# A change to a kernel

A Trainium2 kernel in raw Bass. Each change is traced through the code before it is run; then its result is given, and at the end why.

## The inputs

From the reference program:

~~~python
D_MODEL = 1024
BATCH = 1
SEQ = 256
DEPTH = 2
N_A = DEPTH // 2
N_B = DEPTH - N_A
N_DENSE = (DEPTH + 1) // 2
N_MOE = DEPTH // 2
GLA_HEADS = 4
GLA_DK = D_MODEL // 2 // GLA_HEADS
GLA_DV = D_MODEL // GLA_HEADS
GLA_QK = GLA_HEADS * GLA_DK
GLA_V = GLA_HEADS * GLA_DV
GLA_GATE_RANK = 16
GLA_GATE_NORM = 16.0
GLA_CHUNK = 64
GLA_IN = 2 * GLA_QK + GLA_V + GLA_GATE_RANK + GLA_V
SB_HEADS = 8
SB_HEAD_DIM = D_MODEL // SB_HEADS
SB_BLOCK = 128
FFN_DIM = 2816
N_EXPERTS = 8
TOP_K = 2
EXPERT_DIM = 3584
RMS_EPS = 1e-6
CTX_LEN = 256
GRID_W = 64
N_EVEN = (DEPTH + 1) // 2
N_ODD = DEPTH // 2
A_GROUPS = 4
A_GROUP_DIM = 128
A_WIDTH = A_GROUPS * A_GROUP_DIM
A_CHUNK = 128
B_HEADS = 4
B_HEAD_DIM = 128
B_WIDTH = B_HEADS * B_HEAD_DIM
B_CONV = 3
GDN_CHUNK = 64
AB_SPLITS = (A_WIDTH, 2 * A_WIDTH, 2 * A_WIDTH + 3 * B_WIDTH, 2 * A_WIDTH + 4 * B_WIDTH,
             2 * A_WIDTH + 4 * B_WIDTH + 2 * B_HEADS)
AB_IN = 2 * A_WIDTH + 4 * B_WIDTH + 4 * B_HEADS
C_HEADS = 8
def setup_inputs(seed=0):
    out = dict(first_inputs(seed))
    for name, value in second_inputs(seed + 1).items():
        if name != "x":
            out[name + "_2"] = value
    return out
def setup_inputs(seed=0):
    import zlib
    import numpy as np
    out = dict(_drawn_inputs(seed))
    spreads = {}
    factors = {'ada_b_2': 2.747,
     'norm1_g_2': 4.412,
     'norm2_g_2': 3.21,
     'a_ln_g_2': 8.0,
     'a_ln_b_2': 24.552,
     'b_norm_g_2': 8.0,
     'mla_q_norm_g_2': 8.0,
     'mla_kv_norm_g_2': 8.0,
     'final_g_2': 8.034}
    for name, (base, spread) in spreads.items():
        noise = np.random.default_rng([zlib.crc32(name.encode()), seed]).standard_normal(out[name].shape)
        drawn = base * np.exp(spread * noise) if base else spread * noise
        out[name] = __import__('jax').numpy.asarray(drawn.astype(out[name].dtype))
    for name, factor in factors.items():
        out[name] = (out[name] * factor).astype(out[name].dtype)
    return out
~~~

## The kernel

This version passes the check below. Parts that the changes do not touch are left out, as marked.

~~~python
from contextlib import ExitStack
import numpy as np
import concourse.bass as bass
from concourse import mybir
F32 = mybir.dt.float32
U32 = mybir.dt.uint32
ALU = mybir.AluOpType
ACT = mybir.ActivationFunctionType
AXX = mybir.AxisListType.X
P = 128
D = 1024
KT = D // P
SEQ = 256
TT = SEQ // P
TILE = 2048
RING = 7
CHUNK = 64
H1, DV1 = 4, 256
SBH = 8
EXPERTS = 8
F_MOE = 3584 // P
TILES = 547
# ... lines 23 to 29 stand in the diff
BANKS_PLAIN = [0, 1, 2, 3, 0, 1, 2]
BANKS_CONV = [0, 1, 2, 0, 1, 2, 1]
def since(pattern, s):
    n = len(pattern)
    return next(d for d in range(1, n + 1) if pattern[(s - d) % n] == pattern[s])
class Done:
    def __init__(self, sem, chain):
        self.sem, self.n, self.chain = sem, 0, chain
    def by(self, ins):
        ins.then_inc(self.sem, 1)
        self.n += 1
        self.chain[-1][self] = self.n
        return self.n
def build(nc, stream, params, where, out):
    order = []
    n_tiles = stream.shape[0]
    width = params.shape[1]
    with ExitStack() as ctx:
        def sb(name, shape, dt=F32):
            return ctx.enter_context(nc.sbuf_tensor(name, shape, dt))
        def sem(name):
            return ctx.enter_context(nc.semaphore(name))
        ring = sb("ring", [P, RING, TILE])
        par = sb("par", [P, width])
        h = sb("h", [P, TT, D])
        cx = sb("cx", [P, TT, D])
        hT = sb("hT", [P, KT, 2 * SEQ])
        ARENA = 19968
        arena = sb("arena", [P, ARENA])
        ada = sb("ada", [P, 2, 48, 2])
        small = sb("small", [P, 512])
        ps = ctx.enter_context(nc.psum_tensor("ps", [P, 8, 512], F32))
        landed = [sem(f"landed{i}") for i in range(RING)]
        params_in = sem("params_in")
        rest_in = sem("rest_in")
        x_in = sem("x_in")
        stored = sem("stored")
        chain = [{}]
        tile_used = Done(sem("tile_used"), chain)
        pe_done = Done(sem("pe_done"), chain)
        act_done = Done(sem("act_done"), chain)
# ... lines 71 to 73 left out
        def after_all(eng):
            for d in everyone:
                n = d.n if len(chain) == 1 else chain[-1].get(d, 0)
                if n and not (len(chain) > 1 and eng.engine == nc.tensor.engine and d in (tile_used, pe_done)):
                    eng.wait_ge(d.sem, n)
# ... lines 79 to 87 left out
        def link(eng, done, ins):
            eng.wait_ge(done.sem, done.by(ins))
# ... lines 90 to 93 left out
        def reset(at=0):
            cur[0] = at
        def take(*shape):
            n = int(np.prod(shape))
            assert cur[0] + n <= ARENA, (cur[0], n)
# ... lines 99 to 105 left out
        ident, ones = c("ident"), c("ones")
        block = ctx.enter_context(nc.Block())
        @block.sync
        def _(sp):
            first = where["first"]
            sp.dma_start(par[:, 0:first], params[:, 0:first]).then_inc(params_in, 16)
            for t in range(RING):
                sp.dma_start(ring[:, t, :], stream[t]).then_inc(landed[t], 16)
# ... lines 114 to 116 left out
        def load_turns(sp, first, end):
            with sp.Fori(first, end) as turn:
                for s in range(RING):
                    sp.wait_ge(tile_used.sem, turn * RING + (s - RING + 1))
                    sp.dma_start(ring[:, s, :], stream[turn * RING + s]).then_inc(landed[s], 16)
        def weights(pe, kind=None):
# ... lines 123 to 125 left out
            pe.wait_ge(landed[t % RING], 16 * (t // RING + 1))
            return ring[:, t % RING, :]
# ... lines 128 to 148 left out
        def token_rows(banks, src, tok0, ktiles, cols=512, kper=4, kind=None):
            @block.tensor
            def _(pe):
                claim(pe, *banks)
                for t0 in range(0, ktiles, kper):
                    w = weights(pe, kind).rearrange("p (k n) -> p k n", k=kper)
                    for n, b in enumerate(banks):
# ... lines 156 to 164 left out
        def norm_T_steps(x, outs, tok0, scratch, bank0=0, at=0, keep=False):
            for t in range(TT):
                @block.scalar
                def _(act):
                    after_all(act)
                    link(act, act_done, nc.scalar.activation(scratch[:, t, :], x[:, t, :], ACT.Square,
                                                             accum_out=small[:, at + t:at + t + 1]))
            yield
            @block.vector
            def _(dve):
                dve.wait_ge(act_done.sem, act_done.n)
                link(dve, dve_done, nc.vector.tensor_scalar(small[:, at + 2:at + 4], small[:, at:at + 2], 1.0 / D, EPS,
                                                            ALU.mult, ALU.add))
            @block.gpsimd
            def _(pool):
                pool.wait_ge(dve_done.sem, dve_done.n)
                inverse_root(pool, small[:, at + 4:at + 6], small[:, at + 2:at + 4])
            yield
            for t in range(TT):
                @block.vector
                def _(dve):
                    dve.wait_ge(pool_done.sem, pool_done.n)
                    o, i_ = (scratch[:, t, :], x[:, t, :]) if keep else (scratch[:, t, 0:P], ident)
                    link(dve, dve_done, nc.vector.tensor_scalar(o, i_, small[:, at + 4 + t:at + 5 + t], None,
                                                                ALU.mult))
                for q in range(2):
                    b = bank0 + (2 * t + q) % 3
                    @block.tensor
                    def _(pe):
                        claim(pe, b)
                        pe.wait_ge(dve_done.sem, dve_done.n)
                        for j in range(4):
                            cols = slice((4 * q + j) * P, (4 * q + j + 1) * P)
                            o = ps[:, b, j * P:j * P + P]
                            if keep:
                                last = nc.tensor.transpose(o, scratch[:, t, cols], ident)
# ... lines 201 to 203 left out
                for q in range(2):
                    b = bank0 + (2 * t + q) % 3
                    @(block.vector, block.scalar)[q]
                    def _(eng):
                        eng.wait_ge(pe_done.sem, pe_done.n - 1 + q)
# ... lines 209 to 234 left out
        SQUARES, SPREADS, ROOTS = 128, 136, 140
        def wait_marks(eng, marks):
            for d, n in marks:
                eng.wait_ge(d.sem, n)
        def out_stage(src, ktiles, ntt, x, outs_of, diag, gate=None, hidden_ready=None, kept=None, last_rows=None):
# ... lines 240 to 243 left out
            if gate:
# ... lines 245 to 248 left out
                def _(dve):
                    after_all(dve)
                    for n, (st, q) in enumerate(groups):
                        col = 24 * which + 16 + 4 * q
                        last = nc.vector.tensor_tensor(
                            scr[:, n, :].rearrange("p (a b) -> p a b", a=4), ident.unsqueeze(1).to_broadcast([P, 4, P]),
# ... lines 255 to 257 left out
            def products(n, t, first):
                b = down[n][t]
                @block.tensor
                def _(pe):
                    claim(pe, b)
                    for k in range(ktiles):
                        at = first + k // kper
                        if t == 0 and k % kper == 0:
                            pe.wait_ge(landed[at % RING], 16 * (at // RING + 1))
                        if n == t == 0 and hidden_ready:
                            hidden_ready(pe, k)
                        w = ring[:, at % RING, :].rearrange("p (k n) -> p k n", k=kper)
# ... lines 270 to 291 left out
            def add(n, t, summed, rows_known):
# ... lines 293 to 305 left out
                def _(act):
                    act.wait_ge(dve_done.sem, dve_done.n)
                    at = SQUARES + 2 * t + n
                    act_done.by(nc.scalar.activation(ps[:, b, :], xs, ACT.Square, accum_out=small[:, at:at + 1]))
# ... lines 310 to 326 left out
            def scale(t):
                r = small[:, ROOTS + t:ROOTS + t + 1]
                @block.vector
                def _(dve):
                    dve.wait_ge(pool_done.sem, pool_done.n)
                    o, i_ = (diag[:, t, :], ident) if kept is None else (kept[:, t, :], x(t))
                    dve_done.by(nc.vector.tensor_scalar(o, i_, r, float(D) ** 0.5, ALU.mult, ALU.mult))
                return dve_done.n
            def turn_tile(t, scaled):
                marks = []
                for b, q in zip(turned[t], range(2)):
                    @block.tensor
                    def _(pe):
                        claim(pe, b)
                        pe.wait_ge(dve_done.sem, scaled)
                        for j in range(4):
# ... lines 343 to 346 left out
                            else:
                                last = nc.tensor.transpose(o, kept[:, t, cols], ident)
# ... lines 349 to 351 left out
            def fill(t, marks):
                for b, q in zip(turned[t], range(2)):
                    @(block.vector, block.scalar)[q]
                    def _(eng):
                        eng.wait_ge(pe_done.sem, marks[q])
# ... lines 357 to 413 left out
        for eng in (block.tensor, block.scalar, block.vector, block.gpsimd):
            @eng
# ... lines 416 to 424 left out
        def _(act):
            act.wait_ge(dve_done.sem, dve_done.n)
            link(act, act_done, nc.scalar.activation(cond[:, :, 0:2], c("cond").rearrange("p (k n) -> p k n", k=KT),
                                                     ACT.Silu))
        arow = arena[:, ARENA - 2 * 256:].rearrange("p (a n) -> p a n", a=2)
        picks = ident.rearrange("p (j m) -> p j m", j=LANES)[:, :, 0:2]
        def ada_lane():
# ... lines 432 to 437 left out
            for n in range(groups):
                @block.tensor
                def _(pe):
# ... lines 441 to 444 left out
                    for j in range(LANES):
                        pe.wait_ge(landed[(t + j) % RING], 16 * ((t + j) // RING + 1))
                        order.append("ada")
                    for k in range(KT):
                        for j in range(LANES):
                            w = ring[:, (t + j) % RING, k * 256:k * 256 + 256]
# ... lines 451 to 479 left out
        def transpose_rows(src, ntt, evac):
            for t in range(ntt):
                for q in range(2):
                    b = 4 + q
                    @block.tensor
                    def _(pe):
                        after_all(pe) if t == q == 0 else None
                        claim(pe, b)
                        for j in range(4):
                            last = nc.tensor.transpose(ps[:, b, j * P:j * P + P],
                                                       src[:, t, (4 * q + j) * P:(4 * q + j + 1) * P], ident)
# ... lines 491 to 504 left out
        def gla_parts():
# ... lines 506 to 518 left out
            assert cur[0] <= ARENA - ADA_ROOM
# ... lines 520 to 605 left out
        def gla_steps():
# ... lines 607 to 642 left out
            for n in range(4):
# ... lines 644 to 646 left out
                def _(act):
                    act.wait_ge(tile_used.sem, tile_used.n)
                    act_done.by(nc.scalar.activation(rT[:, 2 * n:2 * n + 2, :].rearrange("p h t -> p (h t)"),
                                                     ps[:, b, :], ACT.Silu))
# ... lines 651 to 714 left out
            yT = hT
            yield from transpose_rows(oo, TT, lambda part, k, t: nc.vector.scalar_tensor_tensor(
                yT[:, k, t * P:t * P + P], part, c("gla_head")[:, k % 2:k % 2 + 1], rT[:, k, t * P:t * P + P],
# ... lines 718 to 723 left out
        for eng in (block.tensor, block.scalar, block.vector, block.gpsimd):
            @eng
# ... lines 726 to 730 left out
        def feed_forward(nf, hid, sg, finish, ready):
            t0 = tile_used.n
            def up(pe, f, parts):
                w = ring[:, (t0 + f) % RING, :].rearrange("p (k n) -> p k n", k=KT)
# ... lines 735 to 742 left out
            def begin(pe, f):
                pe.wait_ge(landed[(t0 + f) % RING], 16 * ((t0 + f) // RING + 1))
# ... lines 745 to 763 left out
            def _(act):
                for f in range(nf):
# ... lines 766 to 768 left out
                    nc.scalar.activation(sg[:, f % RING, :], ps[:, BANKS_PLAIN[f % RING], 0:SEQ],
                                         ACT.Silu).then_inc(ffn_silu, 1)
            @block.vector
            def _(dve):
                for f in range(nf):
                    dve.wait_ge(ffn_silu, f + 1)
                    nc.vector.tensor_tensor(hid[:, f, :], sg[:, f % RING, :],
# ... lines 776 to 823 left out
        def _(dve):
            dve.wait_ge(pool_done.sem, pool_done.n)
            for t in range(TT):
                dve_done.by(nc.vector.tensor_scalar(ctx_diag[:, t, :], ident, small[:, 166 + t:167 + t], float(D) ** 0.5,
# ... lines 828 to 831 left out
        sg = take(RING, SEQ)
        diag = take(4, P)
        finish, ready = out_stage(hT, KT, TT, lambda t: h[:, t, :], lambda t: [(hT, c("ffn0"), None)], diag)
        feed_forward(F_FFN, hid, sg, finish, ready)
# ... lines 836 to 847 left out
        assert cur[0] <= mark - KT * SEQ
# ... lines 849 to 857 left out
        def first_key_tile():
            w = ring[:, tile_used.n % RING, :].rearrange("p (k n) -> p k n", k=KT)
# ... lines 860 to 899 left out
        def scores(p):
            @block.tensor
            def _(pe):
                claim(pe, *zb(p))
                pe.wait_ge(dve_done.sem, max(keys_known[p], queries_known[p]))
                for i in range(HEADS2):
                    hh = 2 * p + i
                    o = ps[:, zb(p)[i], :]
                    nc.tensor.matmul(o[:, 0:SEQ], kT[:, hh, 0:P], qT[:, hh, :], start=True, stop=False,
                                     skip_group_check=True)
                    last = nc.tensor.matmul(o[:, SEQ:COLS3], kT[:, hh, P:SEQ], qT[:, hh, P:SEQ],
                                            start=False, stop=False, skip_group_check=True)
# ... lines 912 to 927 left out
        def stay(p):
            s_, w_ = sp_[p % 2], ww[p % 2]
            @block.tensor
            def _(pe):
                pe.wait_ge(dve_done.sem, summed[p])
                for i in range(HEADS2):
                    o = ps[:, zb(p)[i], :]
                    for to, lhs, rhs in ((slice(0, SEQ), c("sb_later"), s_[:, i, 0:SEQ]),
                                         (slice(SEQ, COLS3), c("sb_later"), s_[:, i, SEQ:COLS3]),
                                         (slice(P, SEQ), c("minus"), s_[:, i, SEQ:COLS3]),
                                         (slice(0, P), ident, c("sb_never")),
                                         (slice(SEQ, COLS3), ident, c("sb_never"))):
                        last = nc.tensor.matmul(o[:, to], lhs, rhs, start=False, stop=False, skip_group_check=True)
                pe_done.by(last)
            @block.scalar
            def _(act):
                act.wait_ge(pe_done.sem, pe_done.n)
                weighed[p] = act_done.by(nc.scalar.activation(w_, ps[:, zb(p)[0]:zb(p)[0] + 2, 0:COLS3], ACT.Exp))
                for b in zb(p):
                    freed[b] = [(act_done, act_done.n)]
        def outputs(p):
            w_ = ww[p % 2]
            @block.tensor
            def _(pe):
                claim(pe, 2)
                pe.wait_ge(act_done.sem, weighed[p])
                pe.wait_ge(dve_done.sem, values_known[p // 2])
                for i in range(HEADS2):
                    hh, o = 2 * p + i, i * SEQ
                    nc.tensor.matmul(ps[:, 2, o:o + SEQ], v[:, 0, hh * P:hh * P + P], w_[:, i, 0:SEQ],
                                     start=True, stop=False)
                    last = nc.tensor.matmul(ps[:, 2, o + P:o + SEQ], v[:, 1, hh * P:hh * P + P], w_[:, i, SEQ:COLS3],
                                            start=False, stop=True)
                pe_done.by(last)
            @block.vector
            def _(dve):
                dve.wait_ge(pe_done.sem, pe_done.n)
                dve_done.by(nc.vector.tensor_copy(oT[:, 2 * p:2 * p + 2, :],
                                                  ps[:, 2, :].rearrange("p (h t) -> p h t", h=HEADS2)))
                freed[2] = [(dve_done, dve_done.n)]
        keys(0), queries(0), scores(0)
        keys(1), stay(0), queries(1), scores(1)
        values(0), stay(1), outputs(0)
        keys(2), outputs(1), queries(2), scores(2)
        keys(3), stay(2), queries(3), scores(3)
        values(1), stay(3), outputs(2), outputs(3)
# ... lines 974 to 980 stand in the diff
        moe_spread = sem("moe_spread")
        moe_place = sem("moe_place")
        reset()
        xn = take(TT, D)
        @block.tensor
        def _(pe):
            pe.wait_ge(dve_done.sem, dve_done.n)
        xT = hT[:, :, SEQ:2 * SEQ]
        finish, ready = out_stage(oT, KT, TT, lambda t: h[:, t, :], lambda t: [(xT, c("ffn1"), None)], None, kept=xn)
        finish()
        hid = take(F_MOE, CAP)
        sg = take(2, CAP)
        hTe = take(KT, CAP)
        pick = take(TT, EXPERTS, P)
        place = take(EXPERTS, SEQ)
        yT = take(KT, CAP)
        y = take(D)
        lg = take(TT, EXPERTS)
        top = take(TT, 8)
        idx = arena[:, cur[0]:cur[0] + 16].bitcast(U32).rearrange("p (t n) -> p t n", t=TT)
        cur[0] += 16
        idf = take(TT, 8)
        wsel = take(TT, 4)
        first_is, second_is = take(TT, EXPERTS), take(TT, EXPERTS)
        chosen = take(TT, EXPERTS)
        gates = take(TT, EXPERTS)
        rank_count = take(TT + 1, EXPERTS)
        rank = rank_count[:, 0:TT, :]
        rest = small[:, 256:272].rearrange("p (t n) -> p t n", t=TT)
        over = small[:, 272:274]
        flag = small[:, 274:275].bitcast(U32)
        @block.tensor
        def _(pe):
            after_all(pe)
            wr = c("router").rearrange("p (k n) -> p k n", k=KT)
            for t in range(TT):
                for k in range(KT):
                    last = nc.tensor.matmul(ps[:, 4, t * EXPERTS:(t + 1) * EXPERTS], xT[:, k, t * P:t * P + P],
                                            wr[:, k, :], start=(k == 0), stop=(k == KT - 1))
            pe_done.by(last)
        @block.vector
        def _(dve):
            after_all(dve)
            link(dve, dve_done, nc.vector.tensor_copy(lg.rearrange("p t n -> p (t n)"), ps[:, 4, 0:TT * EXPERTS]))
# ... lines 1025 to 1028 left out
            each = lambda x: x.to_broadcast([P, TT, EXPERTS])
# ... lines 1030 to 1035 left out
        def _(pe):
            for t in range(TT):
                for half in range(2):
                    nc.tensor.matmul(ps[:, 2 * t + half, :], ident, h[:, t, half * 512:half * 512 + 512],
                                     start=True, stop=False, skip_group_check=True)
# ... lines 1041 to 1054 left out
        gate_diag = take(TT, EXPERTS, P)
# ... lines 1056 to 1061 left out
        def _(dve):
            dve.wait_ge(pe_done.sem, ranks_summed)
            link(dve, dve_done, nc.vector.tensor_copy(rank_count.rearrange("p t n -> p (t n)"), ps[:, 4, 0:24]))
            dve_done.by(pick_of(dve, 0))
        first_picked = dve_done.n
        @block.vector
        def _(dve):
            link(dve, dve_done, nc.vector.tensor_reduce(over[:, 0:1], rank_count[:, TT, :], AXX, ALU.max))
            dve_done.by(nc.vector.tensor_scalar(flag, over[:, 0:1], float(CAP), None, ALU.is_gt))
        flag_known = dve_done.n
        def gates_now(dve):
            each = lambda x: x.to_broadcast([P, TT, EXPERTS])
            dve.wait_ge(act_done.sem, exps_known)
            link(dve, dve_done, nc.vector.tensor_scalar(wsel[:, :, 2], wsel[:, :, 1], 1.0, None, ALU.add))
            link(dve, dve_done, nc.vector.reciprocal(wsel[:, :, 2], wsel[:, :, 2]))
            link(dve, dve_done, nc.vector.tensor_tensor(wsel[:, :, 3], wsel[:, :, 1], wsel[:, :, 2], ALU.mult))
            nc.vector.tensor_tensor(first_is, first_is, each(wsel[:, :, 2:3]), ALU.mult)
            link(dve, dve_done, nc.vector.tensor_tensor(second_is, second_is, each(wsel[:, :, 3:4]), ALU.mult))
            link(dve, dve_done, nc.vector.tensor_tensor(gates, first_is, second_is, ALU.add))
            link(dve, dve_done, nc.vector.tensor_scalar(rest, rank, float(CAP), None, ALU.is_ge))
            link(dve, dve_done, nc.vector.tensor_tensor(rest, rest, gates, ALU.mult))
        exps_known = act_done.n
        def gates_on_diagonal(t):
            return nc.vector.tensor_tensor(
                gate_diag[:, t, :, :], ident.unsqueeze(1).to_broadcast([P, EXPERTS, P]),
                gates[:, t, :].unsqueeze(2).to_broadcast([P, EXPERTS, P]), ALU.mult)
        def place_products(first):
            for e in range(first, first + 4):
                for t in range(TT):
                    o = (e % 2) * SEQ + t * P
                    last = nc.tensor.matmul(ps[:, 6 + (e - first) // 2, o:o + P], pick[:, t, e, :],
                                            gate_diag[:, t, e, :], start=True, stop=True)
            return last
        moe_rows = sem("moe_rows")
        moe_ctx = sem("moe_ctx")
        moe_ctx_out = sem("moe_ctx_out")
        moe_rows_out = sem("moe_rows_out")
        last_spread = []
        nf = F_MOE
        kd = nf // 4
        per = nf + 2 * kd
# ... lines 1103 to 1108 stand in the diff
                    for m in (0, 64):
                        last = nc.tensor.matmul(ps[m:m + 64, 4 + k // 4, (k % 4) * P:(k % 4) * P + CAP],
# ... lines 1111 to 1119 stand in the diff
                last = nc.vector.tensor_tensor(
# ... lines 1121 to 1149 stand in the diff
                    last = nc.tensor.matmul(ps[:, 6 + q, j * P:j * P + P],
                                            cx[:, t, (4 * q + j) * P:(4 * q + j + 1) * P], ctx_diag[:, t, :],
                                            start=True, stop=True)
            return last
        def ctx_columns(t, q):
            (_, _), (gain, shift) = first_mod
            for j in range(4):
                k = 4 * q + j
                o, i_ = hT[:, k, t * P:t * P + P], ps[:, 6 + q, j * P:j * P + P]
                if q == 0:
                    last = nc.vector.tensor_scalar(o, i_, gain[:, k:k + 1], shift[:, k:k + 1], ALU.mult, ALU.add)
                else:
                    last = nc.scalar.activation(o, i_, ACT.Identity, bias=shift[:, k:k + 1], scale=gain[:, k:k + 1])
            return last
        flagged = {}
        routed = [(d, d.n) for d in everyone if d.n]
        def read_flag(eng, name):
            eng.wait_ge(dve_done.sem, flag_known)
            flagged[name] = eng.value_load(flag[0:1, 0:1], min_val=0, max_val=1)
        @block.tensor
        def _(pe):
            claim(pe, 5, 6, 7)
            pe.wait_ge(dve_done.sem, first_picked)
            gather(pe, 0)
# ... lines 1174 to 1209 stand in the diff
                        pe.wait_ge(landed[slot(k0)], wait_of(k0))
                        w = ring[:, slot(k0), :].rearrange("p (k n) -> p k n", k=4)
                        for j in range(4):
                            for q in range(4):
                                for m in (0, 64):
                                    last = nc.tensor.matmul(ps[m:m + 64, 6 + half, q * P:q * P + CAP],
                                                            w[:, j, q * P + m:q * P + m + 64],
# ... lines 1217 to 1232 stand in the diff
                        nc.scalar.activation(place[:, 4 * n + 2:4 * n + 4, :].rearrange("p e t -> p (e t)"), ps[:, 7, :],
                                             ACT.Copy).then_inc(moe_rows_out, 1)
                    if e == 0 and s - 1 in CTX_AT:
                        n = CTX_AT.index(s - 1)
                        act.wait_ge(moe_ctx, n + 1)
                        ctx_columns(n, 1).then_inc(moe_ctx_out, 1)
                    if e == 1 and s == 0:
                        read_flag(act, "act")
# ... lines 1241 to 1256 stand in the diff
                        picked = pick_of(dve, s - PICKS_AT + 1)
                        if s < PICKS_AT + TT:
                            gates_on_diagonal(s - PICKS_AT)
                        if s == PICKS_AT + EXPERTS - 2:
                            picked.then_inc(moe_rows, 1)
                    if e == 0 and s - 1 in ROWS_AT:
                        n = ROWS_AT.index(s - 1)
                        dve.wait_ge(moe_rows, n + 2)
                        nc.vector.tensor_copy(place[:, 4 * n:4 * n + 2, :].rearrange("p e t -> p (e t)"),
                                              ps[:, 6, :]).then_inc(moe_rows_out, 1)
                    if e == 0 and s - 1 in CTX_AT:
                        n = CTX_AT.index(s - 1)
                        dve.wait_ge(moe_ctx, n + 1)
# ... lines 1270 to 1286 stand in the diff
        for b in range(8):
            freed[b] = [(dve_done, dve_done.n)]
        over_landed = [sem(f"over_landed{n}") for n in range(2)]
        over_used = sem("over_used")
        over_silu = sem("over_silu")
        over_hid = sem("over_hid")
        over_gate = sem("over_gate")
        over_out = sem("over_out")
        over_back = sem("over_back")
        main_end = {d: d.n for d in everyone}
        reset()
        oring = take(2, TILE)
        ohid = take(nf, SEQ)
        osg = take(2, SEQ)
        ogate = take(TT, 1)
        moe_turn = -(-tile_used.n // RING)
        @block.sync
        def _(sp):
            load_turns(sp, 1, moe_turn)
            read_flag(sp, "sp")
            with sp.If(flagged["sp"] > 0):
                for d in everyone:
                    if main_end[d]:
                        sp.wait_ge(d.sem, main_end[d])
                with sp.Fori(0, EXPERTS * per // 2) as i:
                    for s in range(2):
                        sp.wait_ge(over_used, i * 2 + (s + 1))
                        sp.dma_start(oring[:, s, :], stream[i * 2 + (moe_t0 + s)]).then_inc(over_landed[s], 16)
        @block.tensor
        def _(pe):
            with pe.If(flagged["pe"] > 0):
                after_all(pe)
                pe.sem_inc(over_used, 2)
                with pe.Fori(0, EXPERTS) as e:
                    with pe.Fori(0, nf // 2) as g:
                        for s in range(2):
                            pe.wait_ge(over_landed[s], e * (8 * per) + g * 16 + 16)
                            w = oring[:, s, :].rearrange("p (k n) -> p k n", k=KT)
                            pe.wait_ge(over_hid, e * nf + g * 2 + (s + 1))
                            for half in range(2):
# ... lines 1327 to 1333 left out
                    for half in range(2):
                        for d in range(kd):
                            k0 = nf + half * kd + d
                            pe.wait_ge(over_landed[k0 % 2], e * (8 * per) + 16 * (k0 // 2 + 1))
# ... lines 1338 to 1344 left out
                pe.wait_ge(over_out, EXPERTS * 4 + 4)
                for t in range(TT):
                    for half in range(2):
                        last = nc.tensor.matmul(ps[:, 2 * t + half, :], ident, h[:, t, half * 512:half * 512 + 512],
# ... lines 1349 to 1351 left out
        def _(act):
            with act.If(flagged["act"] > 0):
                after_all(act)
                with act.Fori(0, EXPERTS) as e:
                    with act.Fori(0, nf // 2) as g:
                        for s in range(2):
                            act.wait_ge(over_used, e * per + g * 2 + (s + 3))
                            act.wait_ge(over_hid, e * nf + g * 2 + (s + 1))
                            nc.scalar.activation(osg[:, s, :], ps[:, 4 + s, 0:SEQ], ACT.Silu).then_inc(over_silu, 1)
                act.wait_ge(over_back, 1)
        @block.vector
        def _(dve):
            with dve.If(flagged["dve"] > 0):
                after_all(dve)
                dve.sem_inc(over_hid, 2)
# ... lines 1367 to 1370 left out
                with dve.Fori(0, EXPERTS) as e:
                    with dve.Fori(0, nf // 2) as g:
# ... lines 1373 to 1379 left out
                    for half in range(2):
                        dve.wait_ge(over_used, e * per + (2 + nf + (half + 1) * kd))
# ... lines 1382 to 1392 left out
        def two_norms(t):
            gain_row = c("final1")
            taken = {}
            for first in (True, False):
                @block.scalar
                def _(act):
                    q = 1 if first else 0
                    act.wait_ge(pe_done.sem, last_spread[t]) if first else act.wait_ge(dve_done.sem, taken[0])
# ... lines 1401 to 1403 left out
                def _(dve):
                    q = 0 if first else 1
                    dve.wait_ge(pe_done.sem, last_spread[t]) if first else dve.wait_ge(act_done.sem, act_done.n - 1)
# ... lines 1407 to 1416 left out
        def scale_twice(t):
# ... lines 1418 to 1432 left out
            def _(dve):
                dve.wait_ge(pool_done.sem, pool_done.n)
                dve_done.by(nc.vector.tensor_scalar(lat_diag[:, t, :], ident, r[:, 0:1], float(D) ** 0.5,
                                                    ALU.mult, ALU.mult))
            return dve_done.n
        def lat_columns(t, scaled):
            (gain, shift), _ = first_mod
            marks = []
            for q in range(2):
# ... lines 1442 to 1451 left out
                def _(eng):
                    eng.wait_ge(pe_done.sem, pe_done.n)
# ... lines 1454 to 1464 left out
        def first_units(pe, n, tok):
            w = ring[:, (tile_used.n + n) % RING, :].rearrange("p (k n) -> p k n", k=KT)
# ... lines 1467 to 1472 left out
        def _(pe):
            claim(pe, 4, 5, 6, 7)
            for n in range(2):
                t = tile_used.n + n
                pe.wait_ge(landed[t % RING], 16 * (t // RING + 1))
# ... lines 1478 to 1559 left out
        def gate_lane():
            for n in range(2):
# ... lines 1562 to 1566 left out
                def _(act):
                    after_all(act)
                    for i in range(2):
                        act_done.by(nc.scalar.activation(gT[:, 2 * n + i, :], ps[:, 6 + i, :], ACT.Silu))
# ... lines 1571 to 1605 left out
        def conv_lane(lane):
            cb = cbs[lane]
            bank = (2 * lane, 2 * lane + 1)
            for n in ((2, 4), (3, 5), (0, 1))[lane]:
# ... lines 1610 to 1634 left out
                def _(act):
                    after_all(act)
                    for i in range(2):
                        act_done.by(nc.scalar.activation(full[i], cb[:, i, :], ACT.Silu))
                yield
                if kind < 2:
# ... lines 1641 to 1667 left out
                    def _(dve):
                        after_all(dve)
                        for i in range(2):
                            last = nc.vector.tensor_tensor(
                                cb[:, i, :].rearrange("p (t n) -> p t n", t=T4),
                                ident.unsqueeze(1).to_broadcast([P, T4, P]),
# ... lines 1674 to 1692 left out
                if kind > 0:
                    row = (kt, vt)[kind - 1]
                    @block.tensor
                    def _(pe):
                        after_all(pe)
                        for i in range(2):
                            for t in range(T4):
                                last = nc.tensor.transpose(ps[:, bank[i], t * P:t * P + P],
                                                           full[i][:, t * P:t * P + P], ident)
# ... lines 1702 to 1770 left out
        both = lambda m: m.unsqueeze(1).to_broadcast([P, PAIR, P])
# ... lines 1772 to 1787 left out
        def delta_pair(d, pair):
# ... lines 1789 to 1812 left out
            for T in ((0, 1, 2, 3), (1, 0, 3, 2))[d]:
# ... lines 1814 to 1826 left out
                def _(pe):
                    after_all(pe)
                    for n in range(PAIR):
# ... lines 1830 to 1832 left out
                        nc.tensor.matmul(ps[:, ba, hs2], beb[:, hs], ident, start=True, stop=True)
# ... lines 1834 to 2039 left out
        def _(pe):
            after_all(pe)
            for hh in range(GH):
                for t in range(T4):
                    last = nc.tensor.transpose(ps[:, hh, t * P:t * P + P], osum[:, t, hh * P:hh * P + P], ident)
            pe_done.by(last)
        yT = arena[:, 0:KT * 512].rearrange("p (k t) -> p k t", k=KT)
        @block.vector
        def _(dve):
            after_all(dve)
            for hh in range(GH):
                last = nc.vector.scalar_tensor_tensor(yT[:, 4 + hh, :], ps[:, hh, :], c("b_norm"),
# ... lines 2052 to 2060 left out
        finish, ready = out_stage(yT, KT, 4, both_rows, lambda t: [(hT, *shifted[t])], diag, gate=(0, 0, (0, 1), *gate))
# ... lines 2062 to 2068 left out
        def conv_feed_forward(layer, ntok, finish, ready):
# ... lines 2070 to 2078 left out
            def begin(pe, f):
                pe.wait_ge(landed[(t0 + f) % RING], 16 * ((t0 + f) // RING + 1))
# ... lines 2081 to 2084 left out
            def up(pe, f, tok):
                w = ring[:, (t0 + f) % RING, :].rearrange("p (k n) -> p k n", k=KT)
# ... lines 2087 to 2109 left out
            def _(act):
                for f in range(nf):
# ... lines 2112 to 2115 left out
                    for half, buf in enumerate((cg, cu)):
# ... lines 2117 to 2119 left out
                    nc.scalar.activation(cg[:, b, :], cg[:, b, :], ACT.Silu).then_inc(conv_silu, 1)
            @block.vector
            def _(dve):
                for f in range(nf):
                    b = BANKS_CONV[f % RING]
                    dve.wait_ge(conv_centre, 2 * (c0 + f + 1))
                    for half, buf in enumerate((cg, cu)):
# ... lines 2127 to 2130 left out
                    for half, buf in enumerate((cg, cu)):
# ... lines 2132 to 2179 left out
        def key_lane():
            sq = lane_pp[0]
            ka, kb = (lane_pp[2][:, a:a + 32].unsqueeze(1) for a in (0, 32))
            order.extend(["keys", "keys"])
            def part(pe, t, k0, first):
                at = first + k0 // 4
                if t == 0:
                    pe.wait_ge(landed[at % RING], 16 * (at // RING + 1))
# ... lines 2188 to 2190 left out
                w = ring[:, at % RING, :].rearrange("p (k n) -> p k n", k=4)
# ... lines 2192 to 2233 left out
            def _(pe):
                after_all(pe)
                for t in range(T4):
                    for k in range(2):
                        nc.tensor.transpose(ps[:, k, t * P:t * P + P], zkv[:, t, k * P:k * P + P], ident)
                    last = nc.tensor.transpose(ps[:, 2, t * P:t * P + P], kr2[:, t, :], ident)
# ... lines 2240 to 2248 left out
            for what in range(2):
                for part in range(2):
                    @block.tensor
                    def _(pe):
                        after_all(pe)
                        w = (weights(pe, "keys") if part == 0 else ring[:, tile_used.n % RING, :])
# ... lines 2255 to 2279 left out
        def query_lane():
# ... lines 2281 to 2307 left out
            def _(pe):
                after_all(pe)
                for t in range(TT):
                    for k in range(3):
                        last = nc.tensor.transpose(ps[:, 4 + k, t * P:t * P + P], zq[:, t, k * P:k * P + P], ident)
# ... lines 2313 to 2352 left out
            def _(pe):
                after_all(pe)
                for k in range(4):
                    for t in range(TT):
                        last = nc.tensor.transpose(ps[:, 4 + k // 2, (k % 2) * SEQ + t * P:(k % 2) * SEQ + t * P + P],
                                                   qr[:, t, k * P:k * P + P], ident)
# ... lines 2359 to 2367 left out
        def latent_lane(lane):
# ... lines 2369 to 2371 left out
            for hh in range(lane, MH, MLA_LANES):
                ro = 64 * (hh % 2)
                for t in range(TT):
# ... lines 2375 to 2401 left out
                    def _(pe):
                        after_all(pe)
                        for j in range(T4):
                            last = nc.tensor.transpose(ps[:, b1, j * P:j * P + P], pp[:, j * P:j * P + P], ident)
# ... lines 2406 to 2429 left out
        assert cur[0] <= 4864
# ... lines 2431 to 2443 left out
        assert tile_used.n == n_tiles, (tile_used.n, n_tiles)
        @block.sync
        def _(sp):
            load_turns(sp, moe_turn, n_tiles // RING)
            for t in range(n_tiles // RING * RING, n_tiles):
                sp.wait_ge(tile_used.sem, t - RING + 1)
                sp.dma_start(ring[:, t % RING, :], stream[t]).then_inc(landed[t % RING], 16)
# ... lines 2451 to 2455 left out
def weight_stream(i, order):
# ... lines 2457 to 2485 left out
    def in_turn(**lists):
        turn = {kind: iter(tiles_) for kind, tiles_ in lists.items()}
        return [next(turn[kind]) for kind in order if kind in turn]
    tiles.extend(in_turn(ada=of_ada, gla_v=of_values, gla=of_gla))
# ... lines 2490 to 2496 left out
    for half in range(2):
# ... lines 2498 to 2502 left out
    for e in range(EXPERTS):
# ... lines 2504 to 2513 left out
    tiles.extend(in_turn(out_gate=mixer[6:], **{f"qkv{n}": [mixer[n]] for n in range(6)}))
# ... lines 2515 to 2533 left out
    tiles.extend(in_turn(keys=keys, queries=queries))
# ... lines 2535 to 2537 left out
def parameters(i):
# ... lines 2539 to 2551 left out
    out["ident"] = np.eye(P, dtype=f32)
# ... lines 2553 to 2574 left out
    slots[CAP:] = -1
# ... lines 2576 to 2591 left out
        before = (j < k) if d == 0 else (j > k)
# ... lines 2593 to 2606 left out
    early = ["ident", "ones", "cond", "attn0", "ada_b", "w_glr", "gate_up", "gate_b", "gla_sum", "gla_mask", "gla_head"]
    out = {name: out[name] for name in early} | out
    where, at = {"first": sum(out[name].shape[1] for name in early)}, 0
    for name, a in out.items():
        where[name] = (at, a.shape[1])
        at += a.shape[1]
# ... lines 2613 to 2632 left out
~~~

## The check

Each version is built for the chip and then run in the instruction-level simulator with its race detector on. The run must end, and the outputs must be finite and agree with the reference within bounds. A version can fail by a data race, a semaphore race, a deadlock, NaN or inf, wrong values, a read of memory that it has not written, or a refusal by the build. The simulator fills memory that was never written with NaN and refuses most reads of bytes that still belong to an earlier tile. The race detector takes semaphore waits and drains, with what follows from them, as order. Queue order serves between TensorE's matmuls and transposes, except in the row-tile case below; on another engine it does not order a compute instruction's write after an earlier compute instruction's read, whatever the distance. It also counts as data races, when nothing orders them, two engines on one PSUM bank and 32-partition quadrant, reads included; two matmuls from different row tiles of one tiling mode into one bank and quadrant; and two Pool instructions in which different Q7 cores both read or both write the same 16 partitions, the cores being counted from each operand's start partition. A wait on an engine's compute instruction covers its earlier compute instructions. Most reads of SBUF or PSUM bytes last written under another tensor's name are refused, padding included.

## Change 1, to the kernel above

~~~diff
--- before.py
+++ after.py
@@ -23,7 +23,7 @@
 F_FFN = 2816 // P
 FF = 2816
 EPS = 1e-6
-CAP = 96
+CAP = 88
 GH = 4
 MH = 8
 LANES = 4
@@ -974,7 +974,7 @@
         moe_gathered = sem("moe_gathered")
         moe_tokens = sem("moe_tokens")
         moe_silu = sem("moe_silu")
-        moe_hid = sem("moe_hid")
+        moe_hid = [sem(f"moe_hid{j}") for j in range(RING)]
         moe_sums = sem("moe_sums")
         moe_turned = sem("moe_turned")
         moe_y = sem("moe_y")
@@ -1103,6 +1103,12 @@
         moe_t0 = tile_used.n
         slot = lambda k: (moe_t0 + k) % RING
         wait_of = lambda k: 16 * ((moe_t0 + k) // RING + 1)
+        assert nf % RING == 0 and per % RING == 0
+        turns = nf // RING
+        up_bank = (4, 5, 4, 5, 4, 5, 6)
+        def hid_made(eng, m):
+            if m >= 0:
+                eng.wait_ge(moe_hid[m % RING], m // RING + 1)
         def gather(pe, e):
             for k in range(KT):
                 for t in range(TT):
@@ -1111,9 +1117,8 @@
                                                 xn[:, t, k * P + m:k * P + m + 64], pick[:, t, e, 0:CAP],
                                                 start=(t == 0), stop=(t == TT - 1), skip_group_check=True)
             last.then_inc(moe_gathered, 1)
-        TURN_AT, SPREAD_AT = 1, 5
         GATES_AT, PICKS_AT = 0, 2
-        ROWS_AT = (10, 14)
+        ROWS_AT = (10, 15)
         CTX_AT = (18, 22)
         def copy_tokens(dve):
             for q in range(2):
@@ -1121,29 +1126,35 @@
                     hTe[:, 4 * q:4 * q + 4, :], ps[:, 4 + q, :].rearrange("p (k n) -> p k n", k=4)[:, :, 0:CAP],
                     c("ffn1")[:, 4 * q:4 * q + 4].unsqueeze(2).to_broadcast([P, 4, CAP]), ALU.mult)
             last.then_inc(moe_tokens, 1)
-        def turn(pe, e):
-            for q in range(2):
-                pe.wait_ge(moe_sums, 2 * e + q + 1)
-                for k in range(4 * q, 4 * q + 4):
-                    last = nc.tensor.transpose(ps[0:CAP, 6 + q, (k % 4) * P:(k % 4) * P + P], yT[:, k, :], ident)
-                last.then_inc(moe_turned, 1)
-        def spread_rows(pe, e):
+        def turn(pe, e, nth, q):
+            pe.wait_ge(moe_sums, 2 * e + 2 if nth else 2 * e + q + 1)
+            for k in range(4 * q, 4 * q + 4):
+                last = nc.tensor.transpose(ps[0:CAP, 6 + q, (k % 4) * P:(k % 4) * P + P], yT[:, k, :], ident)
+            last.then_inc(moe_turned, 1)
+        def spread_rows(pe, e, halves):
             marks = []
-            for half in range(2):
-                pe.wait_ge(moe_y, 2 * e + half + 1)
+            for nth, half in enumerate(halves):
+                pe.wait_ge(moe_y, 2 * e + nth + 1)
                 for t in range(TT):
                     last = nc.tensor.matmul(ps[:, 2 * t + half, :], place[0:CAP, e, t * P:t * P + P],
                                             y[0:CAP, half * 512:half * 512 + 512], start=False, stop=False,
                                             skip_group_check=True)
-                    if e == EXPERTS - 1 and half == 1:
+                    if e == EXPERTS - 1 and nth == 1:
                         marks.append(pe_done.by(last))
             if e < EXPERTS - 1:
                 last.then_inc(moe_spread, 1)
             return marks
-        def copy_turned(dve, e):
-            for q in range(2):
-                dve.wait_ge(moe_turned, 2 * e + q + 1)
-                nc.vector.tensor_copy(y[0:CAP, q * 512:q * 512 + 512], ps[0:CAP, 6 + q, :]).then_inc(moe_y, 1)
+        def copy_turned(dve, e, nth, q):
+            dve.wait_ge(moe_turned, 2 * e + nth + 1)
+            nc.vector.tensor_copy(y[0:CAP, q * 512:q * 512 + 512], ps[0:CAP, 6 + q, :]).then_inc(moe_y, 1)
+        def up_products(w, j):
+            for half in range(2):
+                for k in range(KT):
+                    for m in (0, 64):
+                        last = nc.tensor.matmul(ps[m:m + 64, up_bank[j], half * P:half * P + CAP],
+                                                w[:, k, half * P + m:half * P + m + 64], hTe[:, k, :],
+                                                start=(k == 0), stop=(k == KT - 1), skip_group_check=True)
+            last.then_inc(tile_used.sem, 1)
         def ctx_products(t):
             for q in range(2):
                 for j in range(4):
@@ -1174,36 +1185,47 @@
             for e in range(EXPERTS):
                 at = e * per
                 pe.wait_ge(moe_tokens, e + 1)
-                for s in range(nf):
+                for s in range(nf if e == 0 else 0):
                     pe.wait_ge(landed[slot(at + s)], wait_of(at + s))
-                    w = ring[:, slot(at + s), :].rearrange("p (k n) -> p k n", k=KT)
-                    pe.wait_ge(moe_hid, e * nf + s + 1)
-                    for half in range(2):
-                        for k in range(KT):
-                            for m in (0, 64):
-                                last = nc.tensor.matmul(ps[m:m + 64, 4 + s % 2, half * P:half * P + CAP],
-                                                        w[:, k, half * P + m:half * P + m + 64], hTe[:, k, :],
-                                                        start=(k == 0), stop=(k == KT - 1), skip_group_check=True)
-                    last.then_inc(tile_used.sem, 1)
-                    if e and s == TURN_AT:
-                        turn(pe, e - 1)
-                    if e and s == SPREAD_AT:
-                        spread_rows(pe, e - 1)
-                    if e == 0 and s in ROWS_AT:
+                    hid_made(pe, s - (2 if 2 <= s % RING < 6 else RING if s % RING == 6 else 3))
+                    if up_bank[s % RING] == 6:
+                        pe.wait_ge(moe_rows_out, 2 * sum(at_ < s for at_ in ROWS_AT))
+                        pe.wait_ge(moe_ctx_out, 2 * sum(at_ < s for at_ in CTX_AT))
+                    up_products(ring[:, slot(at + s), :].rearrange("p (k n) -> p k n", k=KT), s % RING)
+                    if s in ROWS_AT + CTX_AT:
+                        hid_made(pe, max(m for m in range(RING - 1, s, RING)))
+                    if s in ROWS_AT:
                         n = ROWS_AT.index(s)
                         pe.wait_ge(moe_rows, 1)
                         pe.wait_ge(moe_rows_out, 2 * n)
                         place_products(4 * n).then_inc(moe_rows, 1)
-                    if e == 0 and s in CTX_AT:
+                    if s in CTX_AT:
                         n = CTX_AT.index(s)
                         pe.wait_ge(moe_rows_out, 4)
                         pe.wait_ge(moe_ctx_out, 2 * n)
                         ctx_products(n).then_inc(moe_ctx, 1)
-                    if e == 1 and s == 0:
-                        read_flag(pe, "pe")
-                pe.wait_ge(moe_hid, e * nf + (nf + 2))
+                if e:
+                    with pe.Fori(turns * e, turns * e + turns) as g:
+                        for j in range(RING):
+                            pe.wait_ge(landed[slot(j)], g * 16 + (32 * e + wait_of(j)))
+                            if 2 <= j < 6:
+                                pe.wait_ge(moe_hid[j - 2], g + 1)
+                            else:
+                                pe.wait_ge(moe_hid[6 if j == 6 else j + 4], g)
+                            if j == 6:
+                                pe.wait_ge(moe_sums, 2 * e)
+                            up_products(ring[:, slot(j), :].rearrange("p (k n) -> p k n", k=KT), j)
+                if e == 1:
+                    read_flag(pe, "pe")
+                if e:
+                    turn(pe, e - 1, 0, 1)
+                hid_made(pe, e * nf + nf - 2)
                 if e + 1 < EXPERTS:
                     gather(pe, e + 1)
+                hid_made(pe, e * nf + nf - 1)
+                if e:
+                    turn(pe, e - 1, 1, 0)
+                    spread_rows(pe, e - 1, (1, 0))
                 for half in range(2):
                     for d in range(kd):
                         k0 = at + nf + half * kd + d
@@ -1217,16 +1239,17 @@
                                                             hid[:, 4 * d + j, :], start=(d == j == q == 0),
                                                             stop=(d == kd - 1 and j == 3), skip_group_check=True)
                         last.then_inc(tile_used.sem, 1)
-            turn(pe, EXPERTS - 1)
-            last_spread.extend(spread_rows(pe, EXPERTS - 1))
+            for q in range(2):
+                turn(pe, EXPERTS - 1, 0, q)
+            last_spread.extend(spread_rows(pe, EXPERTS - 1, (0, 1)))
         @block.scalar
         def _(act):
             wait_marks(act, routed)
             for e in range(EXPERTS):
                 for s in range(nf):
                     act.wait_ge(tile_used.sem, moe_t0 + e * per + s + 1)
-                    act.wait_ge(moe_hid, e * nf + s + 1)
-                    nc.scalar.activation(sg[:, s % 2, :], ps[:, 4 + s % 2, 0:CAP], ACT.Silu).then_inc(moe_silu, 1)
+                    hid_made(act, e * nf + s - 2)
+                    nc.scalar.activation(sg[:, s % 2, :], ps[:, up_bank[s % RING], 0:CAP], ACT.Silu).then_inc(moe_silu, 1)
                     if e == 0 and s - 1 in ROWS_AT:
                         n = ROWS_AT.index(s - 1)
                         act.wait_ge(moe_rows, n + 2)
@@ -1241,16 +1264,13 @@
         @block.vector
         def _(dve):
             wait_marks(dve, routed)
-            dve.sem_inc(moe_hid, 2)
             dve.wait_ge(moe_gathered, 1)
             copy_tokens(dve)
             for e in range(EXPERTS):
                 for s in range(nf):
                     dve.wait_ge(moe_silu, e * nf + s + 1)
                     nc.vector.tensor_tensor(hid[:, s, :], sg[:, s % 2, :],
-                                            ps[:, 4 + s % 2, P:P + CAP], ALU.mult).then_inc(moe_hid, 1)
-                    if e and s == TURN_AT:
-                        copy_turned(dve, e - 1)
+                                            ps[:, up_bank[s % RING], P:P + CAP], ALU.mult).then_inc(moe_hid[s % RING], 1)
                     if e == 0 and s == GATES_AT:
                         gates_now(dve)
                     if e == 0 and PICKS_AT <= s < PICKS_AT + EXPERTS - 1:
@@ -1270,17 +1290,21 @@
                         ctx_columns(n, 0).then_inc(moe_ctx_out, 1)
                     if e == 1 and s == 0:
                         read_flag(dve, "dve")
+                if e:
+                    copy_turned(dve, e - 1, 0, 1)
                 if e + 1 < EXPERTS:
                     dve.wait_ge(moe_gathered, e + 2)
                     copy_tokens(dve)
                 if e:
+                    copy_turned(dve, e - 1, 1, 0)
                     dve.wait_ge(moe_spread, e)
                 for half in range(2):
                     dve.wait_ge(tile_used.sem, moe_t0 + e * per + nf + (half + 1) * kd)
                     nc.vector.tensor_copy(yT[:, 4 * half:4 * half + 4, :],
                                           ps[:, 6 + half, :].rearrange("p (k n) -> p k n", k=4)[:, :, 0:CAP])\
                         .then_inc(moe_sums, 1)
-            copy_turned(dve, EXPERTS - 1)
+            for q in range(2):
+                copy_turned(dve, EXPERTS - 1, q, q)
             dve.wait_ge(moe_ctx_out, 4)
             dve_done.by(nc.vector.tensor_copy(small[:, 480:481], small[:, 481:482]))
         tile_used.n += EXPERTS * per
~~~

### Trace

1. The diff, hunk by hunk.
- CAP goes from 96 to 88. It touches hid, sg, hTe, yT, the PSUM column ranges, `slots[CAP:]`, rest and flag.
- moe_hid becomes seven semaphores.
- New names appear: turns, up_bank and hid_made. Bank 6 joins banks 4 and 5 for the up products.
- ROWS_AT changes from (10, 14) to (10, 15), and TURN_AT and SPREAD_AT go.
- turn, spread_rows and copy_turned take an order (nth, q or halves). up_products is new.
- The PE body is unrolled for e = 0 and uses Fori for e ≥ 1. Turn and spread move to after the up products.
- Scalar and vector take the new waits, and `dve.sem_inc(moe_hid, 2)` goes.

2. Loop arithmetic. F_MOE = 28, kd = 7 and per = 42, so both asserts hold and turns = 4. For e = 1, g runs 4..7. Tile at + 7(g-4e) + j has slot(j), since 42 is 6·7. Its landing count is 16·(6e + g - 4e) + wait_of(j) = 16g + 32e + wait_of(j). The code has `g * 16 + (32 * e + wait_of(j))`, the same. At e = 7 and g = 31, tile 294 + 21 + j gives 45 turns, and 2·7 + 31 = 45. This agrees.

3. Does moe_hid count right without the starting 2? Global product m = 28e + s increments moe_hid[m % 7], and m // 7 = 4e + s // 7 = g. `hid_made` waits m // 7 + 1. Only the vector engine increments, one at a time and in order, so each value has one meaning. Negative m skips the wait, which replaces the initial credit.

4. Bank reuse by the up products, up_bank = (4,5,4,5,4,5,6). The previous user of j = 2..5 is m-2; of j = 0 and 1 it is j = 4 and 5 of the previous turn, m-3; of j = 6 it is m-7. Unrolled: `s - (2 if 2 <= s % RING < 6 else RING if s % RING == 6 else 3)`. In Fori: `moe_hid[j - 2], g + 1`, and otherwise `moe_hid[6 if j == 6 else j + 4], g`. At g = 4, j = 0, moe_hid[4] >= 4 means s = 25 of expert 0. Each hid product waits on moe_silu, so the scalar read is covered too. First trips s = 0 and 1 use the banks of gather(0), released by `pe.wait_ge(moe_tokens, e + 1)`.

5. Can scalar and vector meet in one bank? Scalar is at most one tile ahead of vector, by `hid_made(act, e * nf + s - 2)`. Neighbouring tiles always use different banks (5 then 6, 6 then 4). The same wait frees sg[s % 2].

6. Bank 6 during expert 0, where place and ctx products also use 6 and 7.
- s = 6 is covered by `claim(pe, 5, 6, 7)`.
- Place at s = 10 waits hid 6 through the max over range(6, 10, 7), and moe_rows 1 from the vector engine at s = 8.
- s = 13 waits moe_rows_out >= 2; scalar and vector give these at their s = 11, whose products PE has already issued.
- Place at 15 waits hid 13. Ctx at 18 waits rows_out 4, given at s = 16.
- s = 20 waits rows_out 4 and ctx_out 2, given at s = 19. Ctx at 22 waits hid 20 and ctx_out 2.
- s = 27 waits ctx_out 4, given at s = 23.
No wait asks for work queued behind it. Bank 7 is also free for the down products by the s = 27 wait.

7. Bank 6 for e ≥ 1: the vector engine's yT copy of half 0 reads it. `if j == 6: pe.wait_ge(moe_sums, 2 * e)` comes first, and expert e-1 brings moe_sums to 2e. The vector engine reaches that after the down products of e-1, which PE issued earlier. No cycle.

8. End of an expert, e = 1. PE: turn(0, 0, 1) waits moe_sums 2 and writes bank 7, last read by the yT copy. `hid_made(pe, e * nf + nf - 2)` waits s = 26, freeing bank 5, and earlier bank 4, for gather(2). Meanwhile scalar and vector may still read s = 27 in bank 6, a different bank. Then s = 27 is waited, turn(0, 1, 0) writes bank 6, and spread (1, 0) follows.
Vector: copy_turned(0, 0, 1) waits moe_turned 1; then moe_gathered 3 and copy_tokens; copy_turned(0, 1, 0) waits moe_turned 2; then moe_spread 1. The orders on the two queues match, so no deadlock appears. spread nth 0 uses half 1 after moe_y 1, which is y columns 512..1023, just what q = 1 wrote. The halves agree.
The down products then write banks 6 and 7 after moe_y 2, so the copies have read both. They read hid after moe_hid[6] >= 4(e+1).

9. Write-after-read in SBUF. y is rewritten in expert e after moe_spread e-1, waited in expert e-1. yT is rewritten after tile_used of the down products, later on PE than both turns, and a semaphore on a matmul covers earlier ones. hTe is rewritten after moe_gathered, incremented behind the last up product. hid of e+1 comes after the vector engine's tile_used wait for both down halves.

10. The last expert. turn(7, 0, q) waits moe_sums 15 and 16; copy_turned(7, q, q) waits moe_turned 15 and 16; spread (0, 1) waits moe_y 15 and 16, with marks on nth 1, the last half. Expert 6's spread increments moe_spread to 7, which e = 7 waits. The counts end even.

11. Accumulation bits. The Trainium skill's PSUM page says that a start clears the whole bank's bits on the written quadrants. In bank 6, half 1's start clears the bits of the finished half 0, whose data stays. The down group starts at d = j = q = 0 for each m and clears whatever the up products and transposes left; q = 1..3 then overwrite. Banks 0..3, carrying the running sum with start=False, are not touched by the new uses.

12. CAP = 88. Column slices `q * P:q * P + CAP` stay inside 128-column blocks. Transposes write partitions 0..87, copies read 0..87, and spread contracts over 88. The arena shrinks by 28·8 + 16 + 64 + 64 = 368 columns. More tokens can overflow: flag uses count > CAP and rest uses rank >= CAP, so 88 fit exactly and the remainder goes to the conditional path. Parts of that path are left out; the printed waits depend on over_ semaphores and main_end, not on moe_hid. A newly taken path is a residual risk.

13. read_flag on PE moves after expert 1's Fori. It still waits flag_known, and the register is used in If later, past more Fori loops. The printed lines show nothing that reuses it. The six added semaphores cannot be totalled against the 256 on the core, of which some are reserved, from the printed lines.

14. Weighing. Every new bank handover and count closes. The riskiest new access is the up product into bank 6 in the Fori, closed by `pe.wait_ge(moe_sums, 2 * e)` together with moe_hid[6]; next is gather while s = 27 is still being read, closed by the different bank. What remains is the overflow path at the smaller CAP and the register loops on PE. The forecast is a pass.

Verdict before the run: it passes the check (chance of passing: 83 in 100).

### Result

The version passed the check.

## Why change 1 passed

A near version failed with a data race:

~~~text
PsumBankConflict: PSUM bank conflict (core 0): PE WRITE(ps) and the earlier DVE READ(ps) both use PSUM bank 6, partitions 0-31, and nothing orders them: the earlier instruction is DVE instruction #256 and engine PE is only synchronized with DVE instructions through #254.
Prior Instruction I-10828 : DVE TensorCopy wait:S[moe_rows]>=2 out=[dt.float32@arena_set+7440:[[19968, 128], [1, 512]]] in=[dt.float32@ps_set+3072:[[4096, 128], [1, 512]]]  update:S[moe_rows_out]++1
[cut]
~~~

From that version to this one:

~~~diff
--- before.py
+++ after.py
@@ -1119,5 +1119,5 @@
             last.then_inc(moe_gathered, 1)
         GATES_AT, PICKS_AT = 0, 2
-        ROWS_AT = (10, 14)
+        ROWS_AT = (10, 15)
         CTX_AT = (18, 22)
         def copy_tokens(dve):
@@ -1189,5 +1189,10 @@
                     pe.wait_ge(landed[slot(at + s)], wait_of(at + s))
                     hid_made(pe, s - (2 if 2 <= s % RING < 6 else RING if s % RING == 6 else 3))
+                    if up_bank[s % RING] == 6:
+                        pe.wait_ge(moe_rows_out, 2 * sum(at_ < s for at_ in ROWS_AT))
+                        pe.wait_ge(moe_ctx_out, 2 * sum(at_ < s for at_ in CTX_AT))
                     up_products(ring[:, slot(at + s), :].rearrange("p (k n) -> p k n", k=KT), s % RING)
+                    if s in ROWS_AT + CTX_AT:
+                        hid_made(pe, max(m for m in range(RING - 1, s, RING)))
                     if s in ROWS_AT:
                         n = ROWS_AT.index(s)
~~~

Bank 6 is the place most easily broken. During expert 0 it serves the up products with s % 7 == 6 as well as the place products at s = 10, 15 and the context products at s = 18, 22; the vector engine reads bank 6 and the scalar engine bank 7 on their way out.

The lines that keep it right are `pe.wait_ge(moe_rows_out, 2 * sum(at_ < s for at_ in ROWS_AT))` and its moe_ctx_out twin ahead of the up products in bank 6. At s = 13 PE waits for 2, at s = 20 for rows 4 and context 2, at s = 27 for 4 and 4.

The near version lacks both. Its message shows a DVE TensorCopy that waits moe_rows >= 2, so the first copy into place, which reads bank 6, and nothing orders PE's write there after it, with PE synchronized only through #254. That write is likely the up product at s = 13, whose `hid_made` reaches back only to product 6.

The reverse direction is held by `hid_made(pe, max(...))`: place at s = 10 waits for hid 6, at 15 for hid 13. The deciding rule comes from the check and the message: two engines on one bank and quadrant need an order, reads included. The PSUM page says the same of the chip.

The trace in hindsight. Step 6 decided it: its waits for s = 13, 20 and 27 are waits that the near version lacks, and they recount correctly.

Step 13 says of the flag register "used in If later, past more Fori loops"; on PE the read stands behind expert 1's Fori, and those of experts 2 to 7 follow before the If, so that part is right, and "The six added semaphores" counts only moe_hid, 7 in place of 1, which is also right.

Step 12's doubt about the overflow path rested partly on left-out lines, as did step 13's semaphore total. The pass settles the total; whether the overflow branch ran is not shown.

To carry over. When a rotation of PSUM banks takes in a bank that other side work also uses, check both directions at each shared trip: that the new writer waits for the side work's readers, and that the side work waits for the readers of the rotation's last product there.
